# A change to a kernel

A Trainium2 kernel in raw Bass. Each change is traced through the code before it is run; then its result is given, and at the end why.

## The inputs

From the reference program:

~~~python
D_MODEL = 1024
BATCH = 1
SEQ = 512
DEPTH = 2
DEC_BATCH = 8
DEC_SEQ = 8
PAST_LEN = 4096
PAGE_SIZE = 128
N_META = 16
RET_HEADS = 4
RET_DK = 256
RET_DV = 512
RET_QK = RET_HEADS * RET_DK
RET_V = RET_HEADS * RET_DV
CHUNK = 128
ROPE_BASE = 10000.0
LRU_WIDTH = 1536
LRU_BLOCKS = 16
LRU_BLOCK = LRU_WIDTH // LRU_BLOCKS
CONV_W = 4
LRU_C = 8.0
EPS = 1e-6
SPLIT_IDX = (RET_QK,
             2 * RET_QK,
             2 * RET_QK + RET_V,
             2 * RET_QK + 2 * RET_V,
             2 * RET_QK + 2 * RET_V + LRU_WIDTH,
             2 * RET_QK + 2 * RET_V + 2 * LRU_WIDTH,
             2 * RET_QK + 2 * RET_V + 2 * LRU_WIDTH + D_MODEL)
IN_COLS = 2 * RET_QK + 2 * RET_V + 2 * LRU_WIDTH + 2 * D_MODEL
kernel_name = "hybrid_retention_rglru_meta_step"
_drawn_inputs = setup_inputs
def setup_inputs(seed: int = 0) -> dict:
    key = jax.random.key(seed)
    ks = jax.random.split(key, 24)
    f32 = jnp.float32
    a0 = jax.random.uniform(ks[12], (DEPTH, LRU_WIDTH), f32, 0.9, 0.999)
    return {
        "x_prompt": jax.random.normal(ks[0], (BATCH, SEQ, D_MODEL), f32),
        "x_sample": jax.random.normal(ks[1], (DEC_BATCH, DEC_SEQ, D_MODEL), f32),
        "state_ret": 0.3 * jax.random.normal(ks[2], (DEPTH, DEC_BATCH, RET_HEADS, RET_DK, RET_DV), f32),
        "state_conv": jax.random.normal(ks[3], (DEPTH, DEC_BATCH, CONV_W - 1, LRU_WIDTH), f32),
        "state_rglru": 0.5 * jax.random.normal(ks[4], (DEPTH, DEC_BATCH, LRU_WIDTH), f32),
        "meta_tokens": jax.random.normal(ks[5], (N_META, D_MODEL), f32),
        "ln_gain": 1.0 + 0.02 * jax.random.normal(ks[6], (DEPTH, D_MODEL), f32),
        "w_in": jax.random.normal(ks[7], (DEPTH, D_MODEL, IN_COLS), f32) * D_MODEL ** -0.5,
        "conv_w": jax.random.normal(ks[8], (DEPTH, CONV_W, LRU_WIDTH), f32) * CONV_W ** -0.5,
        "conv_b": 0.01 * jax.random.normal(ks[9], (DEPTH, LRU_WIDTH), f32),
        "w_r": jax.random.normal(ks[10], (DEPTH, LRU_BLOCKS, LRU_BLOCK, LRU_BLOCK), f32) * LRU_BLOCK ** -0.5,
        "b_r": 0.01 * jax.random.normal(ks[11], (DEPTH, LRU_WIDTH), f32),
        "w_i": jax.random.normal(ks[13], (DEPTH, LRU_BLOCKS, LRU_BLOCK, LRU_BLOCK), f32) * LRU_BLOCK ** -0.5,
        "b_i": 0.01 * jax.random.normal(ks[14], (DEPTH, LRU_WIDTH), f32),
        "lru_lambda": jnp.log(a0) - jnp.log1p(-a0),
        "gn_gain": 1.0 + 0.02 * jax.random.normal(ks[15], (DEPTH, RET_V), f32),
        "w_a": jax.random.normal(ks[16], (DEPTH, RET_V, D_MODEL), f32) * RET_V ** -0.5,
        "w_b": jax.random.normal(ks[17], (DEPTH, LRU_WIDTH, D_MODEL), f32) * LRU_WIDTH ** -0.5,
        "w_o": jax.random.normal(ks[18], (DEPTH, D_MODEL, D_MODEL), f32) * D_MODEL ** -0.5,
        "final_gain": 1.0 + 0.02 * jax.random.normal(ks[19], (D_MODEL,), f32),
    }
def setup_inputs(seed=0):
    import zlib
    import numpy as np
    out = dict(_drawn_inputs(seed))
    spreads = {}
    factors = {'b_r': 23.056, 'b_i': 8.0, 'gn_gain': 6.314, 'final_gain': 8.029}
    for name, (base, spread) in spreads.items():
        noise = np.random.default_rng([zlib.crc32(name.encode()), seed]).standard_normal(out[name].shape)
        drawn = base * np.exp(spread * noise) if base else spread * noise
        out[name] = __import__('jax').numpy.asarray(drawn.astype(out[name].dtype))
    for name, factor in factors.items():
        out[name] = (out[name] * factor).astype(out[name].dtype)
    return out
~~~

## The kernel

This version passes the check below. Parts that the changes do not touch are left out, as marked.

~~~python
import concourse.bass as bass
from concourse import mybir
from contextlib import ExitStack
import numpy as np
D_MODEL, DEPTH, SEQ, N_META = 1024, 2, 512, 16
DEC_BATCH, DEC_SEQ, PAST_LEN = 8, 8, 4096
HEADS, DK, DV = 4, 256, 512
LRU, LRU_BLOCK, CONV_W, LRU_C = 1536, 96, 4, 8.0
EPS, ROPE_BASE = 1e-6, 10000.0
P = 128
TP = N_META + SEQ
TS = DEC_BATCH * DEC_SEQ
# ... lines 13 to 102 left out
class Phase:
    def __init__(self, before, passes, units, jobs):
        ring = [name for name, _ in jobs if name[0] != "apart"]
# ... lines 106 to 118 left out
        self.after = (self.job0 + passes * len(ring), self.unit0 + passes * units, self.full0 + passes * full)
def halves(name, ends):
    return [((name, 0), 0), ((name, 1), ends)]
def phases():
# ... lines 123 to 125 left out
    r += [(("apart", u), 1) for u in range(3)] + [(("v", j), j // 3) for j in range(4)]
# ... lines 127 to 135 left out
    for g in range(2):
        def apart(which):
            return [(("apart", g, which, gate, n), 0) for gate in range(2) for n in range(2)]
        for t in range(5):
            l += halves(("proj", g, t), 1)
        l += apart(0) + halves(("proj", g, 5), 1) + apart(1)
        for gate in range(2):
            l += halves(("gate", g, 3, gate), 0)
        l += apart(2)
# ... lines 145 to 157 left out
def trunk(nc, x_in, w_units, gate_w, packs, final_gain, consts, decay, state_ret,
# ... lines 159 to 164 left out
    with ctx:
# ... lines 166 to 210 left out
        qk, qk_hi, vo, vtok_lo, vtok_hi, ktok, ktok_hi, kst, vst, kst3, sc, sc_hi, zz, qz, S = (
            R[n][1] for n in ("qk", "qk_hi", "vo", "vtok_lo", "vtok_hi", "ktok", "ktok_hi", "kst", "vst", "kst3",
                              "sc", "sc_hi", "zz", "qz", "S"))
# ... lines 214 to 263 left out
        bank = [pair[i // 2][:, i % 2 * 512:i % 2 * 512 + 512] for i in range(RING)]
        sums = [pair[2][:, 0:512], pair[2][:, 512:1024]]
        v_last, o_last = pair[3][:, 0:512], pair[3][:, 512:1024]
        grown = sums + [v_last, o_last]
        kt_bank = [sums[0], sums[1], sums[0]]
        def sem(name):
            return ctx.enter_context(nc.semaphore(name))
        unit_in = [sem(f"unit_in{i}") for i in range(RING)]
        unit_hi, unit_lo, unit_done = sem("unit_hi"), sem("unit_lo"), sem("unit_done")
        psum_full = sem("psum_full")
        bank_free = [sem(f"bank_free{i}") for i in range(RING)]
        const_in, trig_in, ones_ready, x_ready, x_stored, x_again = (sem(n) for n in (
            "const_in", "trig_in", "ones_ready", "x_ready", "x_stored", "x_again"))
        gain_in = sem("gain_in")
        xgh_ready, xg_ready = sem("xgh_ready"), sem("xg_ready")
        x_init = [sem(f"x_init{i}") for i in range(KT // 2)]
        sq_ready, sqs_ready, sum_ready, std_ready, xnf_ready, xnh_ready, xn_ready = (sem(n) for n in (
            "sq_ready", "sqs_ready", "sum_ready", "std_ready", "xnf_ready", "xnh_ready", "xn_ready"))
        lam_ready, lamexp_ready, par_ready = sem("lam_ready"), sem("lamexp_ready"), sem("par_ready")
        oapl_ready = sem("oapl_ready")
        qz_clear = sem("qz_clear")
        lp_in, dec_in, qk_ready = sem("lp_in"), sem("dec_in"), sem("qk_ready")
        qkh_ready, qkl_ready, kt_full, kt_free, kt_ready, kth_ready = (sem(n) for n in (
            "qkh_ready", "qkl_ready", "kt_full", "kt_free", "kt_ready", "kth_ready"))
        vth_ready, scm_ready, sch_ready, zero_ready, rest_ready, scr_in, st_in = (sem(n) for n in (
            "vth_ready", "scm_ready", "sch_ready", "zero_ready", "rest_ready", "scr_in", "st_in"))
        v_tail_full, v_tail_ready = sem("v_tail_full"), sem("v_tail_ready")
        zt_ready, ktok_ready, vtok_ready, sc_ready = (sem(n) for n in (
            "zt_ready", "ktok_ready", "vtok_ready", "sc_ready"))
        oraw_ready, o_last_full, var_ready, rsd_ready, on_ready = (sem(n) for n in (
            "oraw_ready", "o_last_full", "var_ready", "rsd_ready", "on_ready"))
        s_in = [sem(f"s_in{i}") for i in range(S_RING)]
        s_out = [sem(f"s_out{i}") for i in range(S_RING)]
        s_upd, sp_ready, sp_out = sem("s_upd"), sem("sp_ready"), sem("sp_out")
        spx_hi, spx_lo, tail_full, tail_ready = sem("spx_hi"), sem("spx_lo"), sem("tail_full"), sem("tail_ready")
        grown_full, grown_free = sem("grown_full"), sem("grown_free")
        oa_ready, oah_ready, oal_ready, r_done, ret_stored = (sem(n) for n in (
            "oa_ready", "oah_ready", "oal_ready", "r_done", "ret_stored"))
        gwh_ready, gwl_ready, xch_ready, xcl_ready = (sem(n) for n in (
            "gwh_ready", "gwl_ready", "xch_ready", "xcl_ready"))
        gw_free, gw_in = sem("gw_free"), [sem("gw_in0"), sem("gw_in1")]
        xb_ready, xc_ready, zlt_ready, i_ready, at_ready, sqrt_ready, ob_ready = (sem(n) for n in (
            "xb_ready", "xc_ready", "zlt_ready", "i_ready", "at_ready", "sqrt_ready", "ob_ready"))
        gate_free, mix_in = sem("gate_free"), [sem("mix_in0"), sem("mix_in1")]
        lru_left = sem("lru_left")
        lru_out, obh_ready, obl_ready = sem("lru_out"), sem("obh_ready"), sem("obl_ready")
        ga_ready, ga_used, gb_ready = sem("ga_ready"), sem("ga_used"), sem("gb_ready")
        mg_ready, mgh_ready, mgl_ready = sem("mg_ready"), sem("mgh_ready"), sem("mgl_ready")
        y_ready, y_stored, passed = sem("y_ready"), sem("y_stored"), sem("passed")
        def wait_job(eng, ph, l, it, name):
            p = PH[ph]
            if p.ends[name]:
                eng.wait_ge(unit_done, l * UNITS_LAYER + it * p.units + (p.unit0 + p.nth[name]))
            else:
                eng.wait_ge(psum_full, l * FULL_LAYER + it * p.full + (p.full0 + p.nth[name]))
        def apart(eng):
            eng.sem_inc(passed, 1)
        def psum_of(ph, name):
            return bank[PH[ph].index[name] % RING]
        def freed(ph, name):
            return bank_free[PH[ph].index[name] % RING]
        def wait_bank(eng, ph, l, it, name):
            p = PH[ph]
            n = p.index[name]
# ... lines 328 to 334 stand in the diff
            each = [sum(1 for j in range(KT) if j % g) for g in GROUP]
            return sum(each[:n]) + sum(1 for j in range(k + 1) if j % GROUP[n])
        def is_value(u):
            at = u % UNITS_LAYER
            return at < HEADS * 16 and 4 <= at % 16 < 8
        def arrived(u):
            return 16 * sum(2 if is_value(n) else 1 for n in range(u % RING, u + 1, RING))
        def v_bank(j):
            return psum_of("R", ("v", j)) if j < 4 else v_last
        def split_hi(act, ph, l, it, i):
            p = PH[ph]
            n = i + AHEAD
            if l * UNITS_LAYER + it * p.units + p.unit0 + n >= UNITS:
                return
            act.wait_ge(unit_in[n % RING], arrived(l * UNITS_LAYER + it * p.units + p.unit0 + n))
            act.activation(w_hi[:, n % RING, :], w_raw[:, n % RING, :], ACT.Copy).then_inc(unit_hi, 1)
        def split_lo(dve, ph, l, it, i):
            p = PH[ph]
            n = i + AHEAD
            if l * UNITS_LAYER + it * p.units + p.unit0 + n >= UNITS:
                return
            dve.wait_ge(unit_hi, l * UNITS_LAYER + it * p.units + (p.unit0 + n + 1))
            dve.tensor_tensor(w_lo[:, n % RING, :], w_raw[:, n % RING, :], w_hi[:, n % RING, :].bitcast(f32),
                              SUB).then_inc(unit_lo, 1)
        block = ctx.enter_context(nc.Block())
        @block.sync
        def _(sp):
            def load_x(k):
                sp.dma_start(acc[:, k:k + 2, :].rearrange("p k t -> p (k t)"), x_in[:, k * T:(k + 2) * T])\
                    .then_inc(x_init[k // 2], 16)
            def load_unit(i):
                sp.dma_start(w_raw[:, i, :], w_units[i]).then_inc(unit_in[i], 16)
            sp.dma_start(lp[:, 0:KT], packs[0][:, 0:KT]).then_inc(gain_in, 16)
            load_x(0)
            load_unit(0)
            load_x(2)
            load_x(4)
            load_x(6)
            load_unit(1)
            sp.dma_start(cst[:, 0:C_D4], consts[:, 0:C_D4]).then_inc(trig_in, 16)
            load_unit(2)
            sp.dma_start(cst[:, C_D4:C_W], consts[:, C_D4:C_W]).then_inc(const_in, 16)
            load_unit(3)
            sp.dma_start(fgain[:, :], final_gain).then_inc(const_in, 16)
            sp.wait_ge(zero_ready, 1)
            sp.dma_start(k_scr[:, 3], kst3[0:TAIL, :].bitcast(f32)).then_inc(scr_in, 16)
            for n in range(2):
                sp.dma_start(v_scr[:, 3, :, n * DK:n * DK + DK], kst3[0:TAIL, :].bitcast(f32)).then_inc(scr_in, 16)
            def key_rows(hh):
                sp.wait_ge(ktok_ready, hh + 1)
                if hh:
                    sp.wait_ge(st_in, hh * 64)
                for n, src in enumerate((ktok_hi, ktok_lo, ktok_hi)):
                    sp.dma_start(k_scr[:, n], src[0:TAIL, 4, :].bitcast(f32)).then_inc(scr_in, 16)
            def key_stack(hh):
                sp.wait_ge(scr_in, 48 + hh * 96 + 48)
                sp.dma_start(kst[:, :, :].bitcast(f32), stacked(k_scr)).then_inc(st_in, 16)
                sp.dma_start(kst3[0:STACK * TAILP, :].bitcast(f32), k_scr[0:2].rearrange("s p r e -> (s p r) e"))\
                    .then_inc(st_in, 16)
            def value_stack(hh):
                sp.wait_ge(v_tail_ready, hh + 1)
                for n, src in enumerate((vtok_hi, vtok_hi, vtok_lo)):
                    sp.dma_start(v_scr[:, n], src[0:TAIL, 4, :].bitcast(f32)).then_inc(scr_in, 16)
                sp.wait_ge(scr_in, 48 + hh * 96 + 96)
# ... lines 399 to 429 left out
        def _(pool):
# ... lines 431 to 440 left out
            for l in range(0, DEPTH):
# ... lines 442 to 448 left out
                for h in range(0, HEADS):
# ... lines 450 to 465 left out
                    for pair in range(S_RING // PAIRED):
                        pool.wait_ge(s_upd, hh * (DEC_BATCH // PAIRED) + (pair + 1))
                        apart(pool)
                        for n in range(pair * PAIRED, pair * PAIRED + PAIRED):
                            store_state(n)
                        for n in range(pair * PAIRED, pair * PAIRED + PAIRED):
                            pool.wait_ge(s_out[n], (hh * uses(n) + 1) * 16)
                            apart(pool)
# ... lines 474 to 476 left out
                    for k in range(3):
                        what = (slice(None),) + pieces(l)[k]
                        pool.wait_ge(oah_ready, hh * PARTS + (k + 1))
                        apart(pool)
# ... lines 481 to 483 left out
                    apart(pool)
                    dst = ret_p[ds(l, 1), ds(h, 1), :].rearrange("l h (c p) e -> p (l h c) e", c=2)
                    pool.dma_start(dst, Sp[:, :, :]).then_inc(sp_out, 16)
                    for pair in range(S_RING // PAIRED, DEC_BATCH // PAIRED):
                        pool.wait_ge(s_upd, hh * (DEC_BATCH // PAIRED) + (pair + 1))
                        apart(pool)
# ... lines 490 to 495 left out
                def load_gates(g):
                    pool.wait_ge(gw_free, l * 6 + (g + 1))
                    apart(pool)
# ... lines 499 to 506 left out
                def mixes(g):
                    gg = l * GROUPS + g
                    pool.wait_ge(gw_free, l * 6 + g + 2)
                    for tiles_done, parts in ((2, ((0, 0, 96, 128), (0, 1, 0, 96), (1, 1, 64, 128))), (3, ((1, 2, 0, 64),))):
                        for which, ready in enumerate((xch_ready, xcl_ready)):
                            pool.wait_ge(ready, gg * 3 + tiles_done)
                            apart(pool)
# ... lines 514 to 526 left out
                pool.wait_ge(ob_ready, l * LT + LT)
                apart(pool)
# ... lines 529 to 545 left out
        def _(act):
# ... lines 547 to 586 left out
            for l in range(0, DEPTH):
# ... lines 588 to 594 left out
                for h in range(0, HEADS):
# ... lines 596 to 603 left out
                    for i in range(11):
# ... lines 605 to 613 left out
                        if h == 0:
                            for k in NORM_AT.get(i, ()):
# ... lines 616 to 664 left out
                def xb(it, g, t):
                    gg = l * GROUPS + it * 2 + g
                    if t == 0:
                        act.wait_ge(xc_ready, gg * 3 + 1)
                        apart(act)
# ... lines 670 to 690 left out
                def high_xc(gg, t):
                    act.wait_ge(xc_ready, gg * 3 + (t + 2))
                    apart(act)
                    act.activation(xc_hi[:, t, :], xc[:, t, :], ACT.Copy).then_inc(xch_ready, 1)
                def tanh_zl(it, g, t):
                    gg = l * GROUPS + it * 2 + g
                    if t < 2 and gg >= 1:
                        act.wait_ge(ob_ready, (gg - 1) * 3 + t + 1)
                        apart(act)
                    elif t == 2 and gg >= 2:
                        act.wait_ge(ob_ready, (gg - 2) * 3 + t + 1)
                        apart(act)
                    for n, (a, b) in enumerate(cut(l)):
                        name = (("proj", g, 3 + t), n)
                        wait_job(act, "L", l, it, name)
                        act.activation(zl_of(g, t)[:, a:b], psum_of("L", name)[:, 0:b - a], ACT.Tanh, scale=0.5)\
                           .then_inc(zlt_ready, 1)
                def gates(it, g, which):
                    for gate, (dst, bias) in enumerate(((rr, L_BR), (ii, L_BI))):
                        if which == 3:
                            name = (("gate", g, 3, gate), 1)
                            both = pair[PH["L"].index[name] % RING // 2]
                        else:
                            name = ("apart", g, which, gate, 1)
                            both = pair[2 + gate]
                        wait_job(act, "L", l, it, name)
                        apart(act)
                        for tile, r0, r1 in GATE_ROWS[which]:
                            ins = act.activation(dst[r0:r1, tile, :].rearrange("p (n t) -> p n t", n=2),
                                                 both[r0:r1, :].rearrange("p (n t) -> p n t", n=2)[:, :, 0:HALF],
                                                 ACT.Sigmoid, bias=lp[r0:r1, ds(it * 6 + (bias + g * 3 + tile), 1)])
                        if which == 3:
                            ins.then_inc(freed("L", (name[0], 0)), 1)
                            act.drain().then_inc(freed("L", name), 1)
                        else:
                            ins.then_inc(gate_free, 1)
                def tanh_g(ph, it, i):
                    for n, (a, b) in enumerate(cut(l)):
                        name = (("proj", i), n)
                        if ph == "GB":
                            act.wait_ge(ga_used, l * 16 + it * 8 + (i * 2 + n + 1))
                        wait_job(act, ph, l, it, name)
                        apart(act)
                        act.activation(sg[:, ds(it * 4 + i, 1), a:b].rearrange("p o t -> p (o t)"),
                                       psum_of(ph, name)[:, 0:b - a], ACT.Tanh, scale=0.5)\
                           .then_inc(freed(ph, name), 1)
                        act.drain().then_inc(ga_ready if ph == "GA" else gb_ready, 1)
                xb(0, 0, 0)
                split_hi(act, "L", l, 0, 0)
                for it in range(0, 2):
                    for g in range(2):
                        gg = l * GROUPS + it * 2 + g
                        xb(it, g, 1)
                        split_hi(act, "L", l, it, g * 6 + 1)
                        act.wait_ge(gw_in[g], (l * 2 + it + 1) * 16 * len(GATE_RECTS))
                        act.activation(gw_hi[:, :, :], gw[:, g, :, :], ACT.Copy).then_inc(gwh_ready, 1)
                        high_xc(gg, 0)
                        xb(it, g, 2)
                        split_hi(act, "L", l, it, g * 6 + 2)
                        high_xc(gg, 1)
                        act.activation(spare[:, :], ones[:, 0:8], ACT.Sigmoid)
                        tanh_zl(it, g, 0)
                        split_hi(act, "L", l, it, g * 6 + 3)
                        tanh_zl(it, g, 1)
                        split_hi(act, "L", l, it, g * 6 + 4)
                        high_xc(gg, 2)
                        gates(it, g, 0)
                        tanh_zl(it, g, 2)
                        gates(it, g, 1)
                        act.drain().then_inc(i_ready, 1)
                        gates(it, g, 3)
                        split_hi(act, "L", l, it, g * 6 + 5)
                        split_hi(act, "L", l, it, g * 6 + 6)
                        gates(it, g, 2)
                        act.drain().then_inc(i_ready, 1)
                        act.sem_inc(gw_free, 1)
                        act.wait_ge(par_ready, l + 1)
                        apart(act)
                        for t in range(3):
                            act.activation(aa[:, t, :], rr[:, t, :], ACT.Exp, scale=lam_nc[:, ds(it * 6 + (g * 3 + t), 1)])
                            act.drain()
                            act.activation(rr[:, t, :], rr[:, t, :], ACT.Tanh, scale=lam_c[:, ds(it * 6 + (g * 3 + t), 1)])\
                               .then_inc(at_ready, 1)
                        if (it, g) != (1, 1):
                            xb(it + g, 1 - g, 0)
                        else:
                            tanh_g("GA", 0, 0)
                        act.drain()
                        for t in range(3):
                            act.activation(rr[:, t, :], rr[:, t, :], ACT.Sqrt).then_inc(sqrt_ready, 1)
                for ph in ("GA", "GB"):
                    if ph == "GB":
                        act.wait_ge(ob_ready, l * LT + LT)
                        for k in range(LT):
                            act.activation(ob_hi[:, k, first:], ob[:, k, first:], ACT.Copy).then_inc(obh_ready, 1)
                    for it in range(0, 2):
                        for i in range(4):
                            if (ph, it, i) != ("GA", 0, 0):
                                tanh_g(ph, it, i)
                                split_hi(act, ph, l, it, i)
                done = 0
                for m in range(KT):
                    if m >= 1:
                        split_hi(act, "B", l, 0, done)
                        done += 1
                    act.wait_ge(mg_ready, l * KT + (m + 1))
                    act.activation(xn_hi[:, m, first:], acc[:, m, first:], ACT.Copy).then_inc(mgh_ready, 1)
                    if m % 2 == 0 or m == KT - 1:
                        split_hi(act, "B", l, 0, done)
                        done += 1
                for it in range(0, 2):
                    for i in range(4):
                        k = it * 4 + i
                        if l + 1 == DEPTH and it == 1:
                            break
                        act.wait_ge(x_ready, l * KT + k + 1)
                        if l + 1 < DEPTH:
                            act.wait_ge(lp_in, (l + 2) * 16)
                            if k < KT - 1:
                                gain_hi(l + 1, k)
                                square(l + 1, k, acc[:, k, :])
                            else:
                                square(l + 1, k, acc[:, k, :])
                                gain_hi(l + 1, k)
                        else:
                            square(l + 1, k, acc[:, k, first:], slice(first, T))
                        split_hi(act, "O", l, it, i)
            for n, (a, b) in enumerate(cut(DEPTH - 1)):
                for k in range(4, KT):
                    act.wait_ge(x_ready, (DEPTH - 1) * KT + 4 + n * 4 + (k - 3))
                    if k in (5, 6):
                        act.wait_ge(sqs_ready, added(DEPTH, 3))
                    if k == 7:
                        act.wait_ge(sqs_ready, added(DEPTH, 3) + 3 * n + 1)
                    dst = sqs[:, 1, a:b] if k == 4 else sq[:, k % 2, a:b]
                    act.activation(dst, acc[:, k, a:b], ACT.Square).then_inc(sq_ready, 1)
# ... lines 827 to 830 left out
        def _(dve):
# ... lines 832 to 865 left out
            for l in range(0, DEPTH):
# ... lines 867 to 889 left out
                for h in range(0, HEADS):
# ... lines 891 to 908 left out
                    def silu(i, which=(0, 1)):
                        for n in which:
                            a, b = cut(l)[n]
                            name = (("proj", i), n)
                            dve.wait_ge(zt_ready, hh * 8 + ((i - 8) * 2 + n + 1))
                            wait_job(dve, "R", l, h, name)
                            dve.scalar_tensor_tensor(zz[:, i - 8, a:b], zz[:, i - 8, a:b], 1.0,
                                                     psum_of("R", name)[:, 0:b - a], ADD, MUL)\
                               .then_inc(freed("R", name), 1)
                    dve.drain()
                    cos_now, sin_now = (trig[:, 0, :], trig[:, 1, :]) if h == 0 else (cos, sin)
                    for i in range(11):
                        turn = rot_k if h == 0 and i == 3 else rot
                        if i < 4:
                            at = i // 2 * 2
                            for n, (a, b) in enumerate(HALVES):
                                name = (("proj", i), n)
                                wait_job(dve, "R", l, h, name)
                                ps = psum_of("R", name)[:, 0:HALF]
                                if i % 2 == 0:
                                    dve.tensor_tensor(qk[:, at, a:b], ps, cos_now[:, a:b], MUL)
                                    dve.tensor_tensor(qk[:, at + 1, a:b], ps, sin_now[:, a:b], MUL)\
                                       .then_inc(freed("R", name), 1)
                                else:
                                    dve.tensor_tensor(turn[:, 0, a:b], ps, sin_now[:, a:b], MUL)
                                    dve.tensor_tensor(turn[:, 1, a:b], ps, cos_now[:, a:b], MUL)\
                                       .then_inc(freed("R", name), 1)
                            dve.drain()
                            if i % 2:
                                dve.tensor_tensor(qk[:, at, :], qk[:, at, :], turn[:, 0, :], SUB)
                                dve.tensor_tensor(qk[:, at + 1, :], qk[:, at + 1, :], turn[:, 1, :], ADD)
                                dve.drain()
                            if i == 1:
                                dve.wait_ge(const_in, 32)
                                dve.wait_ge(qz_clear, l + 1)
                                for c in range(2):
                                    for g in range(2):
                                        at = g * (QUAD + DEC_SEQ) + 16
                                        dve.tensor_tensor(
                                            qz[:, c, :].rearrange("p (j r) -> p j r", j=4)[:, :, at:at + DEC_SEQ],
                                            qk[:, c, TP:T].rearrange("p (j r) -> p j r", j=4)
                                            [:, :, g * DEC_SEQ:g * DEC_SEQ + DEC_SEQ],
                                            cst[:, ds(h * DEC_SEQ + C_GQ, DEC_SEQ)].rearrange("p (o t) -> p o t", o=1)
                                            .to_broadcast([P, 4, DEC_SEQ]), MUL)
                                dve.tensor_tensor(qt[:, :, :], qk[:, 0:2, 4 * P:TP],
                                                  cst[:, h * TAILP + C_QT:(h + 1) * TAILP + C_QT]
                                                  .rearrange("p (o t) -> p o t", o=1).to_broadcast([P, 2, TAILP]), MUL)
                            if i % 2:
                                dve.drain().then_inc(qk_ready, 1)
                            if i == 3:
                                dve.wait_ge(ret_stored, hh + 1)
                        elif i == 9:
                            grow(0, 0)
                            silu(i, (0,))
                            grow(0, 1)
                            silu(i, (1,))
                        elif i >= 8:
                            silu(i)
                        if i in (4, 5):
                            for n in ((0, 1), (2,))[i - 4]:
                                dve.wait_ge(kt_full, hh * 3 + n + 1)
                                for j in KEY_BLOCKS[n]:
                                    rows, at = BLK[j], j % 2 * DK
                                    made = dve.tensor_scalar(ktok[0:rows, j, :], kt_bank[n][0:rows, at:at + DK],
                                                             cst[0:rows, ds(h * TB + (C_KD + j), 1)], None, MUL)
                                made.then_inc(kt_free, 1)
                            if i == 5:
                                dve.drain().then_inc(kt_ready, 1)
                        if i == 7:
                            dve.wait_ge(vth_ready, hh * TB + 1)
                            dve.tensor_tensor(vtok_lo[0:TAIL, 4, :], v_last[0:TAIL, :],
                                              vtok_hi[0:TAIL, 4, :].bitcast(f32), SUB).then_inc(v_tail_ready, 1)
# ... lines 981 to 989 stand in the diff
                        if i == 5:
                            dve.wait_ge(qkh_ready, hh * 2 + 2)
                            dve.tensor_tensor(qk_lo[:, 2:4, :], qk[:, 2:4, :], qk_hi[:, 2:4, :].bitcast(f32), SUB)
                            dve.drain().then_inc(qkl_ready, 1)
                            dve.wait_ge(kth_ready, hh + 1)
                            dve.tensor_tensor(ktok_lo[:, 0:4, :], ktok[:, 0:4, :], ktok_hi[:, 0:4, :].bitcast(f32), SUB)
                            dve.tensor_tensor(ktok_lo[0:TAIL, 4, :], ktok[0:TAIL, 4, :],
                                              ktok_hi[0:TAIL, 4, :].bitcast(f32), SUB)
                            dve.drain().then_inc(ktok_ready, 1)
                        if i == 7:
                            for n, j in enumerate(VALUE_ORDER[1:]):
                                dve.wait_ge(vth_ready, hh * TB + (n + 2))
                                dve.tensor_tensor(vtok_lo[:, j, :], v_bank(j)[:, :], vtok_hi[:, j, :].bitcast(f32),
                                                  SUB).then_inc(freed("R", ("v", j)), 1)
                            dve.drain().then_inc(vtok_ready, 1)
                        if i == 9:
                            grow(1, 0)
                            dve.memset(sc[:, SC_OFF[4]:SC_W], 0.0)
                            dve.drain()
                            dve.wait_ge(dec_in, hh * 16 + 16)
                            for n in range(len(SCORE_JOBS)):
                                name = ("score", n)
                                wait_job(dve, "R", l, h, name)
                                j, a, b, _ = SCORE_JOBS[n][0]
                                made = dve.tensor_tensor(sc[:, SC_OFF[j] + a:SC_OFF[j] + b],
                                                         psum_of("R", name)[:, 0:b - a], dec[:, a:b], MUL)
                                if n < len(SCORE_JOBS) - 1:
                                    made.then_inc(freed("R", name), 1)
                            last, ps = sc[0:TAIL, SC_OFF[4]:SC_W], psum_of("R", name)[:, P:P + TAIL]
                            dve.tensor_tensor(last[:, 0:TAILP], ps[0:TAIL, 0:TAILP],
                                              cst[0:TAIL, ds(h * TAIL + C_D4, TAILP)], MUL)
                            dve.tensor_tensor(
                                last.rearrange("p (j r) -> p j r", j=4)[:, :, 16:32],
                                ps[0:TAIL, TAILP:TAIL].rearrange("p (j r) -> p j r", j=4),
                                cst[0:TAIL, ds(h * TAIL + (C_D4 + TAILP), TS)].rearrange("p (j r) -> p j r", j=4),
                                MUL).then_inc(freed("R", name), 1)
                            dve.drain().then_inc(scm_ready, 1)
                            grow(1, 1)
                            dve.wait_ge(sch_ready, hh + 1)
                            dve.tensor_tensor(sc_lo[:, 0:SC_OFF[4]], sc[:, 0:SC_OFF[4]],
                                              sc_hi[:, 0:SC_OFF[4]].bitcast(f32), SUB)
                            dve.tensor_tensor(sc_lo[0:TAIL, SC_OFF[4]:SC_W], sc[0:TAIL, SC_OFF[4]:SC_W],
                                              sc_hi[0:TAIL, SC_OFF[4]:SC_W].bitcast(f32), SUB)
                            dve.drain().then_inc(sc_ready, 1)
                            split_lo(dve, "R", l, h, i)
                    def variance(j, last):
                        rows = P
                        dve.wait_ge(oraw_ready, hh * TB + (j + 1))
                        dve.bn_stats(stats[0:rows, j, :], o_tok[0:rows, j, :])
                        dve.drain()
                        dve.bn_aggr(mv[0:rows, j, :], stats[0:rows, j, :])
                        dve.drain()
                        last_op = dve.tensor_scalar(mv[0:rows, j, 1:2], mv[0:rows, j, 1:2], EPS, None, ADD)
                        if last:
                            last_op.then_inc(var_ready, 1)
                    def normalize(j):
                        rows = P
                        return dve.tensor_scalar(o_tok[0:rows, j, :], o_tok[0:rows, j, :], mv[0:rows, j, 0:1],
                                                 rstd_gn[0:rows, j:j + 1], SUB, MUL)
                    def low_oa(k):
                        what = (slice(None),) + pieces(l)[k]
                        dve.wait_ge(oah_ready, hh * PARTS + (k + 1))
                        dve.tensor_tensor(oa_lo[what], oa[what], oa_hi[what].bitcast(f32), SUB).then_inc(oal_ready, 1)
                    def gate(c, a, b, ps):
# ... lines 1054 to 1082 left out
                    silu(11, (0,))
# ... lines 1084 to 1101 left out
                    silu(11, (1,))
# ... lines 1103 to 1172 left out
                def silu(it, g, t):
                    gg = l * GROUPS + it * 2 + g
                    for n, (a, b) in enumerate(cut(l)):
                        name = (("proj", g, 3 + t), n)
                        dve.wait_ge(zlt_ready, gg * 6 + (t * 2 + n + 1))
                        wait_job(dve, "L", l, it, name)
                        dve.scalar_tensor_tensor(zl_of(g, t)[:, a:b], zl_of(g, t)[:, a:b], 1.0,
                                                 psum_of("L", name)[:, 0:b - a], ADD, MUL)\
                           .then_inc(freed("L", name), 1)
                def low_xc(gg, t):
                    dve.wait_ge(xch_ready, gg * 3 + (t + 1))
                    dve.tensor_tensor(xc_lo[:, t, :], xc[:, t, :], xc_hi[:, t, :].bitcast(f32), SUB)\
                       .then_inc(xcl_ready, 1)
                def inputs(it, g):
                    gg = l * GROUPS + it * 2 + g
                    for t in range(3):
                        if t < 2:
                            dve.wait_ge(i_ready, gg * 2 + (t + 1))
                        dve.tensor_tensor(ii[:, t, :], ii[:, t, :], xc[:, t, :], MUL)
                        if t == 0:
                            split_lo(dve, "L", l, it, g * 6 + 6)
                    for t in range(3):
                        dve.drain()
                        dve.wait_ge(at_ready, gg * 3 + (t + 1))
                        dve.scalar_tensor_tensor(ii[:, t, :], aa[:, t, :], 1.0, ii[:, t, :], ADD, MUL)
                def scan(it, g, t):
                    gg, tile = l * GROUPS + it * 2 + g, g * 3 + t
                    dve.drain()
                    dve.wait_ge(sqrt_ready, gg * 3 + (t + 1))
                    dve.tensor_tensor(ii[:, t, :], ii[:, t, :], rr[:, t, :], MUL)
                    firsts = aa[:, t, TP:T].rearrange("p (b x) -> p b x", b=DEC_BATCH)[:, :, 0]
                    b_first = ii[:, t, TP:T].rearrange("p (b x) -> p b x", b=DEC_BATCH)[:, :, 0]
                    dve.tensor_tensor(h_first[:, :], firsts,
                                      lp[:, ds(it * (6 * DEC_BATCH) + (L_H0 + tile * DEC_BATCH), DEC_BATCH)], MUL)
                    dve.drain()
                    dve.tensor_tensor(b_first, b_first, h_first[:, :], ADD)
                    dve.memset(firsts, 0.0)
                    dve.drain()
                    dve.tensor_tensor_scan(rr[:, t, :], aa[:, t, :], ii[:, t, :], 0.0, MUL, ADD)
                    dve.drain()
                    dve.tensor_copy(h_new[:, ds(it * 6 + tile, 1), 0:1].rearrange("p o x -> p (o x)"),
                                    rr[:, t, TP - 1:TP])
                    dve.tensor_copy(h_new[:, ds(it * 6 + tile, 1), 1:].rearrange("p o x -> p (o x)"),
                                    rr[:, t, TP:T].rearrange("p (b x) -> p b x", b=DEC_BATCH)[:, :, 7])
                    dve.scalar_tensor_tensor(ob[:, it * 6 + tile, first:], rr[:, t, first:], 0.5, zl_of(g, t)[:, first:],
                                             MUL, MUL).then_inc(ob_ready, 1)
                split_lo(dve, "L", l, 0, 0)
                for it in range(0, 2):
                    for g in range(2):
                        gg = l * GROUPS + it * 2 + g
                        last = None if (it, g) == (0, 0) else (it - 1 + g, 1 - g)
                        conv(it, g, 0)
                        if last:
                            scan(*last, 0)
                        low_xc(gg, 0)
                        conv(it, g, 1)
                        split_lo(dve, "L", l, it, g * 6 + 1)
                        low_xc(gg, 1)
                        dve.wait_ge(gwh_ready, gg + 1)
                        dve.tensor_tensor(gw_lo[:, :, :], gw[:, g, :, :], gw_hi[:, :, :].bitcast(f32), SUB)\
                           .then_inc(gwl_ready, 1)
                        if last:
                            scan(*last, 1)
                        split_lo(dve, "L", l, it, g * 6 + 2)
# ... lines 1237 to 1245 stand in the diff
                        split_lo(dve, "L", l, it, g * 6 + 5)
                        inputs(it, g)
                scan(1, 1, 0)
                scan(1, 1, 1)
                split_lo(dve, "GA", l, 0, 1)
                scan(1, 1, 2)
                for it in range(0, 2):
                    for i in range(4):
                        if (it, i) not in ((0, 0), (0, 1)):
                            split_lo(dve, "GA", l, it, i)
                        for n, (a, b) in enumerate(cut(l)):
                            dve.wait_ge(ga_ready, l * 16 + it * 8 + (i * 2 + n + 1))
                            at = acc[:, ds(it * 4 + i, 1), a:b].rearrange("p o t -> p (o t)")
                            dve.scalar_tensor_tensor(at, sg[:, ds(it * 4 + i, 1), a:b].rearrange("p o t -> p (o t)"),
                                                     1.0, at, ADD, MUL).then_inc(ga_used, 1)
                dve.drain()
                for k in range(LT):
                    dve.wait_ge(obh_ready, l * LT + (k + 1))
                    dve.tensor_tensor(ob_lo[:, k, first:], ob[:, k, first:], ob_hi[:, k, first:].bitcast(f32), SUB)\
                       .then_inc(obl_ready, 1)
                for it in range(0, 2):
                    for i in range(4):
                        split_lo(dve, "GB", l, it, i)
                dve.wait_ge(gb_ready, l * 16 + 16)
                done = 0
                def low_merged(m):
                    dve.wait_ge(mgh_ready, l * KT + (m + 1))
                    dve.tensor_tensor(xn_lo[:, m, first:], acc[:, m, first:], xn_hi[:, m, first:].bitcast(f32), SUB)\
                       .then_inc(mgl_ready, 1)
                for m in range(KT):
                    for n, (a, b) in enumerate(cut(l)):
                        if n == 1 and m >= 1:
                            split_lo(dve, "B", l, 0, done)
                            done += 1
                        name = (("wb", m), n)
                        wait_job(dve, "B", l, 0, name)
                        dve.scalar_tensor_tensor(sg[:, m, a:b], sg[:, m, a:b], 1.0,
                                                 psum_of("B", name)[:, 0:b - a], ADD, MUL)\
                           .then_inc(freed("B", name), 1)
                    dve.drain()
                    dve.tensor_tensor(acc[:, m, first:], acc[:, m, first:], sg[:, m, first:], ADD).then_inc(mg_ready, 1)
                    if m >= 1:
                        low_merged(m - 1)
                    if m == KT - 1:
                        low_merged(m)
                    if m % 2 == 0 or m == KT - 1:
                        split_lo(dve, "B", l, 0, done)
                        done += 1
                dve.wait_ge(x_again, l * 16 + 16)
                def new_x(it, i, n):
                    a, b = cut(l)[n]
                    k, name = it * 4 + i, (("proj", i), n)
                    wait_job(dve, "O", l, it, name)
                    return dve.scalar_tensor_tensor(acc[:, k, a:b], psum_of("O", name)[:, 0:b - a], 0.5,
                                                    xT[:, k, a:b], MUL, ADD)
                for it in range(0, 2):
                    for i in range(4):
                        k = it * 4 + i
                        if l + 1 == DEPTH and it == 1:
                            break
                        for n in range(2):
                            new_x(it, i, n).then_inc(freed("O", (("proj", i), n)), 1)
                        dve.drain().then_inc(x_ready, 1)
# ... lines 1309 to 1346 left out
        def _(pe):
# ... lines 1348 to 1408 left out
            for l in range(0, DEPTH):
                for h in range(0, HEADS):
# ... lines 1411 to 1442 left out
                    def values(u):
# ... lines 1444 to 1461 left out
                        if u < 3:
                            done("R", ("apart", u), ins)
# ... lines 1464 to 1574 left out
                apart(pe)
                def gates(it, g, which):
# ... lines 1577 to 1580 left out
                    for gate in range(2):
# ... lines 1582 to 1586 left out
                        for n, (a, b) in enumerate(HALVES):
# ... lines 1588 to 1591 left out
                            else:
                                name = ("apart", g, which, gate, n)
# ... lines 1594 to 1728 left out
~~~

## The check

Each version is built for the chip and then run in the instruction-level simulator with its race detector on. The run must end, and the outputs must be finite and agree with the reference within bounds. A version can fail by a data race, a semaphore race, a deadlock, NaN or inf, wrong values, a read of memory that it has not written, or a refusal by the build. The simulator fills memory that was never written with NaN and refuses most reads of bytes that still belong to an earlier tile.

## Change 1, to the kernel above

~~~diff
--- before.py
+++ after.py
@@ -328,7 +328,7 @@
             eng.wait_ge(bank_free[n % RING], l * (JOBS_LAYER // RING) + it * (p.count // RING)
                         + ((p.job0 + n) // RING + 1))
         GROUP = [2] + [4] * DEPTH
-        NORM_AT = {1: (0, 1), 2: (2,), 3: (3, 4), 4: (5, 6), 5: (7,)}
+        NORM_AT = {1: (0, 1), 2: (2, 3), 3: (4, 5), 4: (6,), 5: (7,)}
         def buffer(n, k):
             return k // 2 % 2 if GROUP[n] == 2 else k % 2
         def added(n, k):
@@ -981,9 +981,9 @@
                         if i != 9:
                             split_lo(dve, "R", l, h, i)
                         if h == 0:
-                            for k in {1: (0, 1), 2: (2,), 3: (3, 4), 4: (5, 6), 5: (7, 8)}.get(i, ()):
+                            for k in {1: (0, 1), 2: (2, 3), 3: (4, 5), 4: (6,), 5: (7, 8)}.get(i, ()):
                                 norm(k)
-                        if i == 2:
+                        if i == 4:
                             dve.wait_ge(qkh_ready, hh * 2 + 1)
                             dve.tensor_tensor(qt_lo[:, :, :], qt[:, :, :], qt_hi[:, :, :].bitcast(f32), SUB)
                             dve.tensor_tensor(qk_lo[:, 0:2, :], qk[:, 0:2, :], qk_hi[:, 0:2, :].bitcast(f32), SUB)
@@ -1237,9 +1237,9 @@
                         silu(it, g, 0)
                         conv(it, g, 2)
                         low_xc(gg, 2)
+                        silu(it, g, 1)
                         if last:
                             scan(*last, 2)
-                        silu(it, g, 1)
                         silu(it, g, 2)
                         split_lo(dve, "L", l, it, g * 6 + 3)
                         split_lo(dve, "L", l, it, g * 6 + 4)
~~~

### Trace

1. The diff, hunk by hunk.
 - `NORM_AT` (ScalarE): index 3 moves from i=3 to i=2, and index 5 from i=4 to i=3.
 - The DVE table changes the same way and keeps `5: (7, 8)`. The block making `qt_lo` and `qk_lo[:, 0:2]` moves from i=2 to i=4, with its wait on `qkh_ready`.
 - In the L phase, `silu(it, g, 1)` now precedes `scan(*last, 2)`. This touches `zl_of`, `rr`, `ii`, `aa`, `ob` and the banks of `proj(g,4)`.

2. Norm tables. ScalarE gives 0,1 | 2,3 | 4,5 | 6 | 7 and DVE gives 0,1 | 2,3 | 4,5 | 6 | 7,8. Every index occurs once, in order, on both engines. The bodies of `norm` and of the ScalarE loop are left out, so their waits cannot be traced here.

3. The moved low block. Do its sources survive from i=2 to i=4? `qt` is written at i=1. `qk[:, 0:2]` is written at i=0 and i=1 (`at = i // 2 * 2` is 0); i=2 and i=3 write `qk[:, 2:4]`. The data is unchanged, and it still precedes the i=5 block that waits `hh * 2 + 2`. At i=4 DVE first waits `kt_full`. Whether TensorE consumes the low half before producing that is in left-out lines, so this stays open.

4. Can the early `silu(it,g,1)` block? It waits `zlt_ready` gg*6+3 and gg*6+4. These come from `tanh_zl(it,g,1)`, which waits `ob_ready` (gg-1)*3+2. For gg=1 that is 2, met by `scan(*last, 1)`, already issued. The weights of unit g*6+4 need `split_lo` up to g*6+4-AHEAD. The old code ran `silu(2)`, which needs unit g*6+5, also before `split_lo(g*6+3)`, so the moved call needs no later split than that. No cycle appears here.

5. Does `silu(1)` overwrite something `scan(*last, 2)` reads? It writes `zl_of(g, 1)`; the scan reads `zl_of` of the previous group at t=2. `tanh_zl` guards t=2 with `(gg - 2) * 3 + t + 1` against gg-1 for t<2, which indicates alternating storage for t=2. No conflict shows.

6. What did the old order protect? `scan(*last, 2)` reads `rr[:, 2, :]` for the multiply, writes it in `tensor_tensor_scan`, and reads it again for `h_new` and `ob`. ScalarE writes the new group's `rr` in `gates`, via `dst[r0:r1, tile, :]`, and waits there only on `wait_job`. Which chain leads from the scan to that write?

7. Ring jobs per g: six `proj` pairs (indices 0 to 11), then gate 0 at 12,13 and gate 1 at 14,15; "apart" jobs are not in the ring. The RING of four units and `both = pair[... % RING // 2]` put gate 0 in banks 0,1 and gate 1 in banks 2,3. Gate 0 reuses the banks of `proj(g,4)` (8,9), released by `silu(it,g,1)`. Gate 1 reuses those of `proj(g,5)` (10,11), released by `silu(it,g,2)`.

8. Block 3 of a group covers channels 288 to 383, all in tile 2, so `gates(it, g, 3)` writes `rr[:, 2]` for gate 0 and `ii[:, 2]` for gate 1. Old chain: scan, then `silu(1)` with `.then_inc(freed("L", name), 1)`, then TensorE's gate 0, then ScalarE's Sigmoid into `rr`. New chain: `silu(1)` releases banks 0,1 before the scan is issued.

9. Does another wait on ScalarE restore the order? Before `gates(3)` stand `tanh_zl(1)` (`ob_ready` (gg-1)*3+2), `high_xc(gg,2)` (conv 2, before the scan), `gates(0)`, `tanh_zl(2)` (`ob_ready` (gg-2)*3+3) and `gates(1)`. `proj(g,5)` uses banks 2,3, freed by `silu(0)`. With gg=1 none needs `ob_ready` 3, which `scan(*last, 2)` raises. `ii[:, 2]` remains covered, as `silu(2)` still follows the scan; `rr[:, 2]` is not. The Trainium skill's architecture page states that engines run independently and synchronize only through semaphores.

10. The trips: (0,0) has `last` None and is safe; (0,1), (1,0) and (1,1) are all exposed, in both layers. The final `scan(1, 1, 2)` after the loop has no following gates in its layer.

11. Ranking: the unordered write of `rr[:, 2]` by ScalarE against the DVE scan of the previous group comes first. A race detector needs only the missing order, whatever the timing. The hidden waits behind the i=4 move are a lesser risk of deadlock. The forecast is a data race on `rr`.

Verdict before the run: it fails with a data race (chance of passing: 8 in 100).

### Result

The version failed with a data race.

~~~text
RaceCondition: Single-core race (core 0)
WRITE(rr_107) without proper synchronization with prior op READ(rr_107) which is DVE instruction #730, but this WRITE is only synchronized with DVE instructions through #722.
Prior Instruction I-5500 : DVE TensorScalarPtr out=[dt.float32@ob_102_set+1184:[[7104, 128], [1, 592]]] in=[dt.float32@rr_107_set+1184:[[1776, 128], [1, 592]], 0.5, dt.float32@zl_106_set+1184:[[1776, 128], [1, 592]]] op0=AluOpType.mult reverse0=False op1=AluOpType.mult reverse1=False apply_transpose=False is_tensor_scalar_addr=False is_scalar_tensor_tensor=True is_tensor_tensor_scan=False negate_second_output=False  update:S[ob_ready]++1
Current Instruction I-2226 : ACT Activation out=[dt.float32@rr_107_set+1184:[[1776, 128], [1, 592]]] in=[dt.float32@bank0_set:[[1024, 128], [512, 2], [1, 296]], dt.float32@lp_57_set+89:[[504, 128], [1, 1]], 1, 0] func=ActivationFunctionType.Sigmoid  update:S[bank_free0]++1
~~~

## Trying a fix

Steps 8 and 9 found it: offset 1184 is 2 × 592, `rr[:, 2]`. DVE #730, `ob`'s multiply, ends `scan(*last, 2)`; eight computations back, drains uncounted, #722 ends `silu(1)`. ScalarE's Sigmoid needs `ob_ready` at `gg * 3`; waiting there keeps the early `silu`.

~~~diff
--- before.py
+++ after.py
@@ -759,4 +759,6 @@
                         gates(it, g, 1)
                         act.drain().then_inc(i_ready, 1)
+                        if gg >= 1:
+                            act.wait_ge(ob_ready, gg * 3)
                         gates(it, g, 3)
                         split_hi(act, "L", l, it, g * 6 + 5)
~~~

Three scans per group make `gg * 3` exactly the count raised by the previous group's tile 2 scan, so the Sigmoid and the later writes of `ii`, `aa` and `rr` follow it. That scan needs the previous group's square roots, already issued by ScalarE, and the old bank chain already imposed this order, so a cycle is unlikely. A later increment comes from DVE in order. What remains is the moved norms in layer 1, whose bodies are left out. Chance of passing: 88 in 100.

The patched version passed the check.

The run confirms that the wait orders ScalarE's tile 2 Sigmoid after the scan; the patched version was not run on a chip. It is a cure: `ob_ready` is raised by the scan's last read. What it gives up is an overlap of `gates(it, g, 3)` with that scan, which the passing kernel did not have either. The early `silu` stays. The norm moves passed too, but no run tested them alone.

## Why change 1 failed

The deciding rule, from the architecture page of the Trainium skill, is that engines are ordered only by semaphores and unsynchronized access is a real hazard. Before the change the scan stood ahead of the release of banks 0 and 1 in `silu(it, g, 1)`, so the semaphores that guarded those banks also ordered `rr[:, 2, :]`, through TensorE's gate 0. A chip could therefore put gate values into `ob`; not run.

The trace in hindsight. The forecast before the change was right. Steps 7 to 9 decided it: the early bank release, and no other printed wait needing `ob_ready` 3 at gg=1.

One reason in step 8 does not hold. It takes the index 3 of `gates(it, g, 3)` for weight block 3, whose channels 288 to 383 are 96 rows; the message's Sigmoid writes 128 partitions of tile 2, so channels 256 to 383. `GATE_ROWS` is left out, so the link was a guess; the tile and the conclusion stand.

Step 5 on `zl_of` and step 9 on `conv` also rested on left-out lines. So did TensorE's wait for the banks in step 8; the message's #722, the end of `silu(1)`, bears that one out. Step 3's doubt about the low block moved to i=4, and step 2's about the norm tables, are settled for the simulator only: the patched version keeps both moves and passes.

To carry over. When work is moved behind an instruction that raises a semaphore, such as the release of a PSUM bank, list the tiles of that work that another engine accesses after waiting on the semaphore, directly or through a third engine: that semaphore may have been the only order protecting them.
